# A change to a kernel

A Trainium2 kernel in Tile. Each change is traced through the code before it is run; then its result is given, and at the end why.

## The inputs

From the reference program:

~~~python
D_MODEL = 2048
BATCH = 1
SEQ = 256
DEPTH = 1
HEAD_DIM = 128
H_A = 4
H_B = 6
H_C = 6
N_HEADS = H_A + H_B + H_C
H_SOFT = H_B + H_C
MIX_WIDTH = N_HEADS * HEAD_DIM
N_BRANCH = 3
D_FF = -(-(8 * D_MODEL) // (3 * 256)) * 256
Q_BLOCK = 128
MOBA_BLOCK = 256
MOBA_TOPK = 3
MOBA_Q_CHUNK = 32
DILATIONS = ((128, 1), (512, 4), (2048, 16))
BAND_BLOCK = 128
N_BUCKETS = 32
MAX_DISTANCE = 2048
RMS_EPS = 1e-6
NEG_INF = -1e30
kernel_name = 'hybrid_sb_moba_dilated_block'
_drawn_inputs = setup_inputs
def setup_inputs(seed: int = 0) -> dict:
    key = jax.random.key(seed)
    ks = jax.random.split(key, 11)
    def nrm(k, shape, s):
        return jax.random.normal(k, shape, jnp.float32) * s
    return {
        'x': nrm(ks[0], (BATCH, SEQ, D_MODEL), 1.0),
        'g_mix': 1.0 + nrm(ks[1], (DEPTH, D_MODEL), 0.02),
        'w_in': nrm(ks[2], (DEPTH, D_MODEL, 3 * MIX_WIDTH + N_BRANCH * D_MODEL), D_MODEL ** -0.5),
        'q_gain': 1.0 + nrm(ks[3], (DEPTH, H_SOFT, HEAD_DIM), 0.02),
        'k_gain': 1.0 + nrm(ks[4], (DEPTH, H_SOFT, HEAD_DIM), 0.02),
        'w_branch': nrm(ks[5], (DEPTH, MIX_WIDTH, D_MODEL), (MIX_WIDTH / N_BRANCH) ** -0.5),
        'w_out': nrm(ks[6], (DEPTH, D_MODEL, D_MODEL), D_MODEL ** -0.5),
        'g_ffn': 1.0 + nrm(ks[7], (DEPTH, D_MODEL), 0.02),
        'w_gu': nrm(ks[8], (DEPTH, D_MODEL, 2 * D_FF), D_MODEL ** -0.5),
        'w_down': nrm(ks[9], (DEPTH, D_FF, D_MODEL), D_FF ** -0.5),
        'rel_bias': nrm(ks[10], (N_BUCKETS, H_SOFT), 0.5),
    }
def setup_inputs(seed=0):
    import zlib
    import numpy as np
    out = dict(_drawn_inputs(seed))
    spreads = {}
    factors = {'g_mix': 5.4, 'q_gain': 8.0, 'k_gain': 8.0, 'g_ffn': 4.011}
    for name, (base, spread) in spreads.items():
        noise = np.random.default_rng([zlib.crc32(name.encode()), seed]).standard_normal(out[name].shape)
        drawn = base * np.exp(spread * noise) if base else spread * noise
        out[name] = __import__('jax').numpy.asarray(drawn.astype(out[name].dtype))
    for name, factor in factors.items():
        out[name] = (out[name] * factor).astype(out[name].dtype)
    return out
~~~

## The kernel

This version passes the check below. Parts that the changes do not touch are left out, as marked.

~~~python
from contextlib import ExitStack, nullcontext
import numpy as np
import concourse.bass as bass
import concourse.tile as tile
from concourse import mybir
from concourse._compat import with_exitstack
F32 = mybir.dt.float32
F32R = mybir.dt.float32r
U16 = mybir.dt.uint16
AF = mybir.ActivationFunctionType
ALU = mybir.AluOpType
AX = mybir.AxisListType
PSUM = bass.MemoryType.PSUM
DRAM = bass.MemoryType.DRAM
P = 128
D = 2048
S = 256
NT = S // P
KT = D // P
HD = 128
H_A, H_B, H_C = 4, 6, 6
NH = H_A + H_B + H_C
H_SOFT = H_B + H_C
D_FF = 5632
NF = D_FF // P
NB = 512
EPS = 1e-6
SCALE = HD ** -0.5
N_BUCKETS = 32
MAX_DISTANCE = 2048
NEG = -1e30
NDIST = 3 * P - 1
def distance_tables():
# ... lines 34 to 44 left out
    extra = np.concatenate([np.tile(causal, (H_B, 1)), np.tile(dilated, (H_C, 1))])
    return onehot, extra.astype(np.float32)
@with_exitstack
def hybrid_block(ctx: ExitStack, tc: tile.TileContext, x, w_in, w_branch, w_out, w_gu, w_down, rel_bias,
# ... lines 49 to 51 left out
    consts = ctx.enter_context(tc.tile_pool(name="consts", bufs=1))
    small = ctx.enter_context(tc.tile_pool(name="small", bufs=2))
    acc = ctx.enter_context(tc.tile_pool(name="acc", bufs=2, space=PSUM))
    tr = ctx.enter_context(tc.tile_pool(name="tr", bufs=2, space=PSUM))
    pat = ExitStack()
    att = pat.enter_context(tc.tile_pool(name="att", bufs=1, space=PSUM))
    dram = ctx.enter_context(tc.tile_pool(name="dram", bufs=1, space=DRAM))
    consts.tile([P, 276], F32, name="fill")
    fac = consts.tile([P, P], F32, name="fac")
    nc.scalar.dma_start(fac, factors)
    g1, g2 = fac[:, 0:KT], fac[:, KT:2 * KT]
    q_gain, k_gain = (fac[:, 2 * KT + i * H_SOFT:2 * KT + (i + 1) * H_SOFT] for i in range(2))
    ident = consts.tile([P, P], F32, name="ident")
    nc.gpsimd.memset(ident, 0.0)
    tc.keep_in_program_order(nc.gpsimd.affine_select(out=ident, in_=ident, compare_op=ALU.not_equal, fill=1.0, base=0,
                                                     pattern=[[-1, P]], channel_multiplier=1))
    def pool(stack, name, side, bufs=1):
        return stack.enter_context(tc.tile_pool(name=name, bufs=bufs, side=side, reuse_waits="tile"))
    h2_stack, ph1, pm, pgx = ExitStack(), ExitStack(), ExitStack(), ExitStack()
    LINE = 512
    pool(ctx, "rim", "right").tile([P, (LINE - 32) // 4], F32, name="rim")
    wpool = pool(ctx, "wpool", "right", 5)
    scratch = pool(ctx, "scratch", "right", 12)
    gx = pool(pgx, "gx", "right", 2)
    def half_kb(dt=F32):
        return scratch.tile([P, NB], dt, name="sc")
    turn = ["ps", "qs"]
    def banks():
        turn.reverse()
        return [acc.tile([P, NB], F32, name=turn[1]) for _ in range(2)]
    def fetch(dst, src):
        tc.keep_in_program_order(nc.sync.dma_start(dst, src))
    def split(hi, lo, src, pin=False):
        cast, rest = nc.scalar.copy(hi, src), nc.vector.tensor_sub(lo, src, hi.bitcast(F32))
        if pin:
            tc.keep_in_program_order(cast)
            tc.keep_in_program_order(rest)
        return cast, rest
    def block(w, k, col0):
        return w[col0 // NB, k // 2]
    def raw_weights(w, row0, c, col0):
        raw = wpool.tile([P, 2, NB], F32, name="w_raw", bufs=4)
        return raw, nc.sync.dma_start(raw, block(w, row0 // P + c, col0))
    def weights(w, row0, k0, nk, col0, there=()):
        for i, c in enumerate(range(k0, nk, 2)):
            raw = there[i] if i < len(there) else raw_weights(w, row0, c, col0)[0]
            hi = wpool.tile([P, 2, NB], F32R, name="w_hi")
            lo = wpool.tile([P, 2, NB], F32R, name="w_lo")
            split(hi, lo, raw)
            for k in range(2):
                yield c + k, hi[:, k, :], lo[:, k, :]
    stages, slow_stages = [], []
    def advance(queue):
        while queue:
            try:
                next(queue[0])
                return
            except StopIteration:
                queue.pop(0)
    def finish_stages(queue):
        while queue:
            advance(queue)
    def project(acts, k0, w, row0, nk, col0, ps=None, done=0, there=(), last=1):
        ps = ps or banks()
        held = []
        for k, w_hi, w_lo in weights(w, row0, done, nk, col0, there):
            if k:
                advance(stages)
            if k % 2 == 0 and k:
                advance(slow_stages)
            held.append((k, w_hi, w_lo))
            if k < nk - last or k == nk - 1:
                for t in range(NT):
                    for kk, hi, lo in held:
                        product(ps[t], *acts.plain(t, k0 + kk), hi, lo, kk == 0, kk == nk - 1)
                held = []
        return ps
    def woven(w):
        return w.rearrange("p (a b) -> p b a", a=2)
    def product(ps, ah, al, wh, wl, start=False, stop=False):
        how = dict(skip_group_check=True)
        wh, wl = woven(wh), woven(wl)
        nc.tensor.matmul(ps, ah, wh, start=start, stop=False, **how)
        nc.tensor.matmul(ps, ah, wl, start=False, stop=False, **how)
        nc.tensor.matmul(ps, al, wh, start=False, stop=stop, **how)
    def rsqrt_mean(dst, ss, n, cols):
        for _ in rsqrt_parts(dst, ss, n, cols):
            pass
    def rsqrt_parts(dst, ss, n, cols, after=nullcontext, done=None):
        v = small.tile([P, cols], F32, name=f"rs_v{cols}")
        nc.vector.tensor_scalar(v, ss, 1.0 / n, EPS, op0=ALU.mult, op1=ALU.add)
        y = small.tile([P, cols], F32, name=f"rs_y{cols}")
# ... lines 144 to 148 left out
        if done is not None:
            done.append(last)
        yield
        t = small.tile([P, cols], F32, name=f"rs_t{cols}")
# ... lines 153 to 158 left out
    def transpose4(src):
        pt = tr.tile([P, 4, P], F32, name="tr")
        for i in range(4):
            nc.tensor.transpose(pt[:, i, :], src[:, i * P:(i + 1) * P], ident)
        return pt
    class Columns:
        def __init__(self, pl, name, nk):
            self.hi, self.lo = (pl.tile([P, nk, S], F32R, name=f"{name}_{n}") for n in ("hi", "lo"))
        def put(self, c, t, src):
            k, q = slice(4 * c, 4 * c + 4), slice(t * P, (t + 1) * P)
            split(self.hi[:, k, q], self.lo[:, k, q], src)
        def plain(self, t, k):
            return self.hi[:, k, t * P:(t + 1) * P], self.lo[:, k, t * P:(t + 1) * P]
    def sums(t0, t1, pin=False):
        a11, a12, a21, a22 = (a[:, 2 * kh:2 * kh + 2, :] for a in (t0, t1) for kh in range(2))
        first = nc.vector.tensor_sub(a22, a21, a22)
        if pin:
            tc.keep_in_program_order(first)
        nc.vector.tensor_sub(a21, a11, a21)
        nc.vector.tensor_sub(a11, a22, a11)
        nc.vector.tensor_add(a12, a12, a11)
    SUM_AT = {3: (1, 0), 5: (1, 1), 6: (0, 0), 7: (0, 1)}
    class Sums:
        def __init__(self, pl, name, wc, alloc=True):
            self.wc, self.name, self.s = wc, name, {}
            if alloc:
                for c in wc:
                    self.place(pl, c)
        def place(self, pl, c):
            self.s[c] = [pl.tile([P, 4, S], F32R, name=f"{self.name}_s{n}{c}") for n in ("hi", "lo")]
        def put_sums(self, c, t0, t1, whole=None):
            sums(t0, t1)
            if whole is not None:
                split(*self.s[c], whole)
            else:
                for t, a in enumerate((t0, t1)):
                    split(*[x[:, :, t * P:(t + 1) * P] for x in self.s[c]], a)
        def form(self, f, c, j):
            if f in SUM_AT:
                kh, t = SUM_AT[f]
                return [x[:, 2 * kh + j, t * P:(t + 1) * P] for x in self.s[c]]
            return self.plain(*{1: (0, 4 * c + j), 2: (0, 4 * c + 2 + j), 4: (1, 4 * c + 2 + j)}[f])
    class Chunks(Sums):
        def __init__(self, pl, name, n, wc, alloc=True):
            super().__init__(pl, name, wc, False)
            self.t = {}
            if alloc:
                for c in range(n):
                    self.place(pl, c)
        def place(self, pl, c):
            if c in self.wc:
                super().place(pl, c)
                self.t[c] = [[pl.tile(sh, F32R, name=f"{self.name}_{t}{n}{c}") for n in ("hi", "lo")]
                             for t, sh in enumerate(([P, 4, P], [P, 2, P]))]
            else:
                self.t[c] = [pl.tile([P, 4, S], F32R, name=f"{self.name}_{n}{c}") for n in ("hi", "lo")]
        def put(self, c, t, src):
            if c in self.wc:
                split(*self.t[c][t], src[:, 2:4] if t else src)
            else:
                split(*[x[:, :, t * P:(t + 1) * P] for x in self.t[c]], src)
        def plain(self, t, k):
            c, i = k // 4, k % 4
            if c in self.wc:
                return [x[:, i - 2 if t else i] for x in self.t[c][t]]
            return [x[:, i, t * P:(t + 1) * P] for x in self.t[c]]
    class Both(Sums):
        def __init__(self, pl, cols, wc):
            super().__init__(pl, "b", wc)
            self.plain = cols.plain
    WC = (0, 1)
    def load(w, k, col0, pl=None):
        raw = pl.tile([P, 2, NB], F32, name="g_raw", bufs=6 if pl is gx else 4) if pl else wpool.tile([P, 2, NB], F32, name="w_raw", bufs=4)
        (nc.sync.dma_start if w is w_down else fetch)(raw, block(w, k, col0))
        return raw
    def parts(src):
        hi = wpool.tile([P, 2, NB], F32R, name="w_hi")
        lo = wpool.tile([P, 2, NB], F32R, name="w_lo")
        with tc.issue_after(fence.pop().ins) if fence else nullcontext():
            split_last[:] = split(hi, lo, src)
        advance(stages)
        split_count[0] += 1
        if split_count[0] % 2:
            advance(slow_stages)
        return hi, lo
    split_count = [0]
    doubled = []
    split_last, fence = [], []
    def snapshot(ps):
        sb = half_kb()
        nc.scalar.copy(sb, ps)
        return sb
    def add_into(dsts, srcs):
        for d, a in zip(dsts, srcs):
            tc.keep_in_program_order(nc.vector.tensor_add(d, d, a))
    def quarter(acts, w, kh, col0):
        return [load(w, 4 * c + 2 * kh, col0, gx) for c in acts.wc]
    def begin_pair(acts, w, colA, colB):
        b11, b12 = (quarter(acts, w, 0, col0) for col0 in (colA, colB))
        p11 = [parts(b) for b in b11]
        u = [gx.tile([P, 2, NB], F32, name="u") for _ in acts.wc]
        for a, b, d in zip(b11, b12, u):
            nc.vector.tensor_add(d, a, b)
        b21 = quarter(acts, w, 1, colA)
        return p11, b12, u, b21, [parts(b) for b in (u if w is w_gu else b21)]
    def project_pair(acts, w, colA, colB, begun=None, nxt=None, by_dma=False):
        cols = (colA, colB)
        X, Y = banks()
        Z, V = others()
        def form(ps, f, srcs, start, stop, split=False):
            for i, c in enumerate(acts.wc):
                wh, wl = srcs[i] if split else parts(srcs[i])
                for j in range(2):
                    product(ps, *acts.form(f, c, j), wh[:, j], wl[:, j], start and i + j == 0,
                            stop and i + j == len(acts.wc))
        def rest(n, k, p0, p1, start=False, stop=False, raw=None):
            wh, wl = parts(raw or load(w, k, cols[n]))
            for t, ps in ((1, p1), (0, p0)):
                for j in range(2):
                    product(ps, *acts.plain(t, k + j), wh[:, j], wl[:, j], bool(start and t == 1 and j == 0), stop and j == 1)
        ks = [k for c in range(KT // 4) if c not in acts.wc for k in (4 * c, 4 * c + 2)]
        p11, b12, u, b21, second = begun or begin_pair(acts, w, colA, colB)
        form(X, 1, p11, True, True, True)
        if w is w_gu:
            tc.keep_in_program_order(nc.scalar.copy(Y, X))
            form(Z, 5, second, True, True, True)
            doubled[:] = [tc.keep_in_program_order(nc.scalar.copy(V, Z))]
            form(Y, 2, b21, False, False)
        else:
            s1 = snapshot(X)
            form(Y, 2, second, True, False, True)
            form(Z, 5, u, True, True)
            z5 = snapshot(Z)
        plain = [load(w, k, colB) for k in ks[:2]]
        b22 = quarter(acts, w, 1, colB)
        if by_dma:
            for d, a in zip(b12, b22):
                nc.gpsimd.dma_start(d, a, accum_op=ALU.add)
        rest(1, ks[0], Z, V, start=w is not w_gu, raw=plain[0])
        rest(1, ks[1], Z, V, raw=plain[1])
        add_into(u, b22)
        form(X, 6, u, False, True)
        for d, a in zip(u, b21):
            nc.gpsimd.dma_start(d, a, accum_op=ALU.add)
        x2 = snapshot(X)
        rest(1, ks[2], Z, V)
# ... lines 305 to 308 left out
        rest(1, ks[3], Z, V, stop=True)
        c22 = half_kb()
        if w is w_gu:
            nc.vector.tensor_sub(c22, V, x3)
# ... lines 313 to 315 left out
        form(Z, 3, b22, False, True)
        c12 = half_kb()
        nc.vector.tensor_sub(c12, Z, x2)
        for k in ks[:2]:
# ... lines 320 to 324 left out
        if w is w_gu:
            return (Y, X, c12, c22), ahead
        c11 = half_kb()
        nc.vector.tensor_add(c11, Y, s1)
        return (c11, X, c12, c22), ahead
    def idle(n):
        nothing = tr.tile([P, NB], F32, name="tr")
        for _ in range(n):
            tc.keep_in_program_order(nc.tensor.matmul(nothing.rearrange("p (n q) -> p n q", q=P), zeros,
                                                      zeros[:, None, :].to_broadcast([P, NB // P, P]),
                                                      start=True, stop=True))
    x1 = dram.tile([NT, P, D], F32, name="x1")
    p1 = pool(ph1, "p1", "left")
    o_raw = p1.tile([P, NH, S], F32, name="o_raw")
    h = Columns(p1, "h", KT)
    hs = Both(p1, h, WC)
    pa = pool(pat, "pa", "left", 2)
    zeros = half_kb(F32R)[:, :P]
    nc.vector.memset(zeros.bitcast(F32), 0.0)
    def load_x(c, queue):
        xc = [half_kb() for _ in range(NT)]
        for t in range(NT):
            queue(xc[t], x[t * P:(t + 1) * P, c * NB:(c + 1) * NB])
        return xc
    def to_h(acts, src, c, t, g, by_scalar=False):
        pt = transpose4(src)
        tmp = half_kb().rearrange("p (k q) -> p k q", k=4)
        if by_scalar:
            for i in range(4):
                nc.scalar.activation(tmp[:, i], pt[:, i], AF.Copy, scale=g[:, 4 * c + i:4 * c + i + 1])
        else:
            nc.vector.tensor_mul(tmp, pt, g[:, 4 * c:4 * c + 4, None].to_broadcast([P, 4, P]))
        acts.put(c, t, tmp)
        return tmp
    def squares(xc, dst, c, pin=False):
        for t in range(NT):
            sq = nc.scalar.activation(half_kb(), xc[t], AF.Square, accum_out=dst[:, t, c:c + 1])
            if pin:
                tc.keep_in_program_order(sq)
    ss1 = small.tile([P, NT, 2], F32, name="ss1", bufs=1)
    rstd = small.tile([P, NT], F32, name="rstd", bufs=1)
    gq = consts.tile([P, H_SOFT], F32, name="gq")
# ... lines 367 to 369 left out
    for c in range(2, 4):
        whole[c] = gx.tile([P, NT, 4, P], F32, name="g_raw", bufs=6)
    columns = {c: [whole[c][:, t] for t in range(NT)] for c in range(4)}
    raws = [wpool.tile([P, 2, NB], F32, name="w_raw", bufs=4) for _ in range(2)]
# ... lines 374 to 382 left out
    for k in (4, 6):
        raw, issue = raw_weights(w_in, 0, k, V0)
        tc.keep_in_program_order(issue)
        there.append(raw)
    for c in range(2, 4):
        fetch(whole[c], across[c])
    def next_columns(c, t):
        col, g = columns[c][t], g1[:, 4 * c:4 * c + 4]
        if c == 3:
            for i in range(4):
                nc.scalar.activation(col[:, i], col[:, i], AF.Copy, scale=g[:, i:i + 1])
        else:
            nc.vector.tensor_mul(col, col, g[:, :, None].to_broadcast([P, 4, P]))
        h.put(c, t, col)
    def first_columns(t, n, w):
        k = slice(n, n + w)
        c = columns[0][t][:, k]
        nc.vector.tensor_mul(c, c, g1[:, k, None].to_broadcast([P, w, P]))
        nc.scalar.copy(h.hi[:, k, t * P:(t + 1) * P], c)
    def low_part(t, n):
        q, k = slice(t * P, (t + 1) * P), slice(n, n + 2)
        nc.vector.tensor_sub(h.lo[:, k, q], columns[0][t][:, k], h.hi[:, k, q].bitcast(F32))
    ps0 = banks()
    his, los = ([wpool.tile([P, 2, NB], F32R, name=f"w_{n}") for _ in range(2)] for n in ("hi", "lo"))
    W_HI, W_LO = ([t[k // 2][:, k % 2] for k in range(4)] for t in (his, los))
    RAW = [raws[k // 2][:, k % 2] for k in range(4)]
    how = dict(skip_group_check=True, stop=False)
    def high(k):
        nc.scalar.copy(W_HI[k], RAW[k])
    def low(k):
        nc.vector.tensor_sub(W_LO[k], RAW[k], W_HI[k].bitcast(F32))
    def high_high(t, k):
        nc.tensor.matmul(ps0[t], h.plain(t, k)[0], woven(W_HI[k]), start=k == 0, **how)
    def high_low(t, k):
        nc.tensor.matmul(ps0[t], h.plain(t, k)[0], woven(W_LO[k]), start=False, **how)
    def low_high(t, k):
        nc.tensor.matmul(ps0[t], h.plain(t, k)[1], woven(W_HI[k]), start=False, **how)
# ... lines 420 to 455 left out
    def rest_of_x():
        for c in range(2, 4):
            for t in range(NT):
                next_columns(c, t)
                yield
    def load_rows():
        for t in range(NT):
            for n in range(2):
                rows.append(gx.tile([P, 2 * NB], F32, name="g_raw", bufs=6))
                fetch(rows[-1], x[t * P:(t + 1) * P, 2 * n * NB:2 * (n + 1) * NB])
                yield
    def squares_of_rows():
        for i, row in enumerate(rows):
            yield
            tc.keep_in_program_order(nc.scalar.activation(row, row, AF.Square,
                                                          accum_out=ss1[:, i // 2, i % 2:i % 2 + 1]))
    def scale_late(gate, c, b):
        sst = small.tile([P, NT], F32, name="sst", bufs=1)
        nc.vector.tensor_reduce(sst, ss1, op=ALU.add, axis=AX.X)
        rsqrt_mean(rstd, sst, D, NT)
        for _ in range(8):
            yield
        v = heads["v", 0]
        for t in range(NT):
            tc.keep_in_program_order(nc.scalar.activation(v[:, t, :], v[:, t, :], AF.Copy, scale=rstd[:, t:t + 1]))
            yield
        keep_gate(c, b, gate)
        tc.keep_in_program_order(nc.scalar.preload_act_table_set("natural_log_exp_and_others"))
        yield
    def sums_of_h():
        for c in WC:
            sums(*columns[c], True)
            yield
            for t in range(NT):
                split(*[x[:, :, t * P:(t + 1) * P] for x in hs.s[c]], columns[c][t])
                yield
    stages.append(rest_of_x())
    before = pa.tile([P, P], F32, name="before", bufs=1)
    nc.gpsimd.memset(before, 1.0)
    nc.gpsimd.affine_select(out=before, in_=before, compare_op=ALU.is_gt, fill=0.0, base=0,
                            pattern=[[1, P]], channel_multiplier=-1)
    neg_after = pa.tile([P, P], F32, name="neg_after", bufs=1)
    nc.gpsimd.memset(neg_after, -1.0)
    nc.gpsimd.affine_select(out=neg_after, in_=neg_after, compare_op=ALU.is_gt, fill=0.0, base=0,
                            pattern=[[-1, P]], channel_multiplier=1)
    neg_ones = pa.tile([P, P], F32, name="neg_ones", bufs=1)
    nc.gpsimd.memset(neg_ones, -1.0)
    vec = dram.tile([H_SOFT, NDIST], F32, name="vec")
    def parameters():
        nc.vector.tensor_mul(gq, q_gain, k_gain)
        nc.vector.tensor_scalar(gq, gq, SCALE, None, op0=ALU.mult)
        yield
        oh_sb, ex_sb, rb_sb = (half_kb() for _ in range(3))
        fetch(oh_sb[:N_BUCKETS, :NDIST], onehot)
        fetch(ex_sb[:H_SOFT, :NDIST], extra)
# ... lines 511 to 513 left out
        pb = tr.tile([P, 4 * P], F32, name="tr")
        nc.tensor.matmul(pb[:H_SOFT, :NDIST], rb_sb[:N_BUCKETS, :H_SOFT], oh_sb[:N_BUCKETS, :NDIST], start=True, stop=True)
        nc.vector.tensor_add(ex_sb[:H_SOFT, :NDIST], ex_sb[:H_SOFT, :NDIST], pb[:H_SOFT, :NDIST])
        nc.gpsimd.dma_start(vec, ex_sb[:H_SOFT, :NDIST])
        yield
    stages.append(parameters())
    stages.append(load_rows())
    def backwards(a):
        return a[..., ::-1]
    W0, W1 = 2 * S, 2 * P
    def diag_blocks(a):
        return (a[:, 0:W0].rearrange("p (h q) -> p h q", h=2)[:, :, 0:P],
                a[:, W0:W0 + W1].rearrange("p (h q) -> p h q", h=2))
    def finish(h0, po):
        nc.scalar.copy(o_raw[:, h0:h0 + 2, :], po)
    def stick_breaking(hl, qT, kT, v):
        z = att.tile([P, 2 * NB], F32, name="att")
# ... lines 531 to 536 left out
        l = pa.tile([P, n], F32, name="p", bufs=1)
# ... lines 538 to 540 left out
        sp = pa.tile([P, n], F32, name="pT", bufs=1)
# ... lines 542 to 550 left out
        c = att.tile([P, 2 * NB], F32, name="att")
# ... lines 552 to 562 left out
        po = tr.tile([P, 2, S], F32, name="tr")
# ... lines 564 to 569 left out
    def softmax_pair(h0, hl, qT, kT, v, bias):
        s = att.tile([P, 2 * NB], F32, name="att")
# ... lines 572 to 577 left out
        p = pa.tile([P, n], F32, name="p", bufs=1)
# ... lines 579 to 582 left out
        st = pa.tile([P, 3, 4], F32, name="sm_st")
        nc.vector.tensor_reduce(st[:, 0, 0:2], p[:, 0:W0].rearrange("p (h k) -> p h k", h=2), op=ALU.max,
                                axis=AX.X, negate=True)
        nc.vector.tensor_reduce(st[:, 0, 2:4], p[:, W0:n].rearrange("p (h k) -> p h k", h=2), op=ALU.max,
                                axis=AX.X, negate=True)
        spans = [slice(0, S), slice(S, W0), slice(W0, W0 + P), slice(W0 + P, n)]
        for j, sl in enumerate(spans):
            nc.scalar.activation(p[:, sl], p[:, sl], AF.Exp, bias=st[:, 0, j:j + 1], accum_out=st[:, 1, j:j + 1])
        nc.vector.reciprocal(st[:, 2, :], st[:, 1, :])
        for j, sl in enumerate(spans):
            nc.vector.tensor_scalar(p[:, sl], p[:, sl], st[:, 2, j:j + 1], None, op0=ALU.mult)
        for _ in range(5):
            yield
        pT2 = pa.tile([P, 6 * P], F32, name="pT", bufs=1)
        pTs = [pT2[:, :3 * P], pT2[:, 3 * P:]]
        for i in range(2):
            pt = tr.tile([P, 4 * P], F32, name="tr")
            nc.tensor.transpose(pt[:, 0:P], p[:, W0 + i * P:W0 + (i + 1) * P], ident)
            nc.tensor.transpose(pt[:, P:2 * P], p[:, i * S:i * S + P], ident)
            nc.tensor.transpose(pt[:, 2 * P:3 * P], p[:, i * S + P:(i + 1) * S], ident)
            nc.scalar.copy(pTs[i].rearrange("p (b q) -> p b q", b=3),
                           backwards(pt[:, :3 * P].rearrange("p (b q) -> p b q", b=3)))
            yield
        yield
        po = tr.tile([P, 2, S], F32, name="tr")
# ... lines 608 to 612 left out
    def rows_to_columns(g, sbs, dst):
        for i in (0, 2, 3):
            tc.keep_in_program_order(nc.scalar.activation(sbs[i], sbs[i], AF.Copy, scale=rstd[:, i % NT:i % NT + 1]))
            if i != 2:
                yield
        if g:
            ss = pa.tile([P, 4 * NT * 2], F32, name="ss", bufs=1)
            for i, sb in enumerate(sbs):
                junk = half_kb()
                for hd in range(4):
                    cols = slice(hd * HD, (hd + 1) * HD)
                    tc.keep_in_program_order(nc.scalar.activation(junk[:, cols], sb[:, cols], AF.Square,
                                                                  accum_out=ss[:, 4 * i + hd:4 * i + hd + 1]))
                    if hd % 2:
                        yield
            rr = pa.tile([P, 4 * NT * 2], F32, name="rr", bufs=1)
            rsqrt_mean(rr, ss, HD, 4 * NT * 2)
            yield
        for i, sb in enumerate(sbs):
            if g:
                sb3 = sb.rearrange("p (h d) -> p h d", h=4)
                nc.vector.tensor_mul(sb3, sb3, rr[:, 4 * i:4 * i + 4, None].to_broadcast([P, 4, HD]))
            yield
            j, t = divmod(i, NT)
            pt = transpose4(sb)
            d = dst[j][:, :, t * P:(t + 1) * P]
            if j:
                nc.scalar.copy(d, pt)
            elif g:
                hs = 4 * g - H_A
                nc.vector.tensor_mul(d, backwards(pt), gq[:, hs:hs + 4, None].to_broadcast([P, 4, P]))
            else:
                nc.scalar.activation(d, pt, AF.Copy, scale=SCALE)
        yield
    def attention(g, qT, kT, v):
        biases = []
        if g:
            for hl in (0, 2):
                bias = pa.tile([P, 2, S], F32, name="bias")
                nc.gpsimd.dma_start(bias, bass.AP(tensor=vec.tensor, offset=vec.offset + (4 * g - H_A + hl) * NDIST,
                                                  ap=[[1, P], [NDIST, 2], [1, S]]))
                biases.append(bias)
        for hl in (0, 2):
            if g:
                yield from softmax_pair(4 * g + hl, hl, qT, kT, v, biases[hl // 2])
            else:
                yield from stick_breaking(hl, qT, kT, v)
            yield
    gate_mem = dram.tile([3, 4, NT, P, NB], F32, name="gate_mem")
    def keep_gate_rows(c, b, t, src, pin=False):
        gt = half_kb()
        op = nc.scalar.activation(gt, src, AF.Sigmoid, scale=rstd[:, t:t + 1])
        if pin:
            tc.keep_in_program_order(op)
        nc.gpsimd.dma_start(gate_mem[b, c, t], gt)
    def keep_gate(c, b, srcs):
        for t in range(NT):
            keep_gate_rows(c, b, t, srcs[t])
    def gates_late(which):
        for at in which:
            keep_gate_rows(*at, True)
            yield
    heads = {}
    def keep_v(g, ps):
        if g == 2:
            v = o_raw[:, 12:16, :].rearrange("p h q -> p (h q)").rearrange("p (t n) -> p t n", t=NT)
        else:
            if g == 1:
                finish_stages(slow_stages)
            v = pa.tile([P, NT, NB], F32, name="v", bufs=1)
        heads["v", g] = v
        for t in range(NT):
            if g:
                nc.scalar.activation(v[:, t, :], ps[t], AF.Copy, scale=rstd[:, t:t + 1])
            else:
                nc.scalar.copy(v[:, t, :], ps[t])
    def attend(g):
        slow_stages.append(attention(g, *heads["qk", g], heads["v", g]))
    def keep_qk(g, q0, q1, k0, k1):
        sbs = [q0, half_kb(), k0, k1]
        nc.scalar.activation(sbs[1], q1, AF.Copy, scale=rstd[:, 1:2])
        heads["qk", g] = qkT = [pa.tile([P, 4, S], F32, name=f"{n}T") for n in "qk"]
        if g:
            stages.append(rows_to_columns(g, sbs, qkT))
        else:
            slow_stages.append(rows_to_columns(g, sbs, qkT))
            attend(g)
    chunks = [(c, b) for c in range(4) for b in range(3)]
    units = [("v", 0), ("gate", chunks[0]), ("qk", 0), ("qk", 1), ("vv", (1, 2)), ("qk", 2), ("qk", 3)]
    units += [("vg", (3, chunks[1]))] + [("gates", chunks[i:i + 2]) for i in range(2, len(chunks), 2)]
    def gate_col(c, b):
        return 3 * NH * HD + b * D + c * NB
    def pair_of(kind, what):
        if kind == "qk":
            return hs, w_in, what * NB, NH * HD + what * NB
        if kind == "gates":
            return hs, w_in, gate_col(*what[0]), gate_col(*what[1])
        if kind == "vv":
            return hs, w_in, V0 + what[0] * NB, V0 + what[1] * NB
        if kind == "vg":
            return hs, w_in, V0 + what[0] * NB, gate_col(*what[1])
    def in_turn():
        turn.reverse()
        return [acc.tile([P, NB], F32, name=turn[1]) for _ in range(2)]
    def beside():
        return [acc2.tile([P, NB], F32, name=n) for n in "zv"]
    def split_o(k0):
        for k, steps in ((k0, 12), (k0 + 4, 4)):
            for _ in range(steps):
                yield
            split(o.hi[:, k:k + 4, :], o.lo[:, k:k + 4, :], o_raw[:, k:k + 4, :], True)
    others = in_turn
    ahead = None
    for (kind, what), after in zip(units, units[1:] + [(None, None)]):
        if kind == "gates" and what[0] == chunks[8]:
            finish_stages(slow_stages)
            pat.close()
            acc2 = ctx.enter_context(tc.tile_pool(name="acc2", bufs=1, space=PSUM))
            others = beside
            o = Columns(pool(ph1, "o", "left"), "o", NH)
        if kind == "gates" and what[0] in (chunks[8], chunks[10]):
            stages.append(split_o(0 if what[0] == chunks[8] else NH // 2))
        nxt = pair_of(*after)
        if kind in ("qk", "gates", "vv", "vg"):
            ps, ahead = project_pair(*pair_of(kind, what), ahead, nxt, others is in_turn)
            if others is in_turn:
                turn.reverse()
        else:
            ps = project(h, 0, w_in, 0, KT, V0 + what * NB if kind == "v" else gate_col(*what),
                         *((ps0, 4, there) if (kind, what) == ("v", 0) else ()))
            ahead = begin_pair(*nxt) if nxt else None
        finish_stages(stages)
        if (kind, what) == ("v", 0):
            keep_v(0, ps)
            stages.append(squares_of_rows())
            slow_stages.append(sums_of_h())
        elif kind == "vv":
            keep_v(1, ps[:2])
            keep_v(2, ps[2:])
            attend(1)
        elif kind == "qk":
            if what == 3:
                finish_stages(slow_stages)
                attend(2)
            keep_qk(what, *ps)
        elif kind == "vg":
            keep_v(3, ps[:2])
            keep_gate(*what[1], ps[2:])
            attend(3)
        elif kind == "gate":
            stages.append(scale_late([snapshot(ps[t]) for t in range(NT)], *what))
        else:
            (c0, b0), (c1, b1) = what
            keep_gate_rows(c0, b0, 1, ps[1])
            late = gates_late([(c0, b0, 0, ps[0]), (c1, b1, 0, ps[2]), (c1, b1, 1, ps[3])])
            if slow_stages:
                finish_stages([late])
            else:
                stages.append(late)
    pgx.close()
    tc.keep_in_program_order(nc.scalar.preload_act_table_set("natural_log_exp_and_others"))
    m = Columns(pool(pm, "pm", "right"), "m", KT)
    def to_m(c, srcs):
        for t in range(NT):
            m.put(c, t, transpose4(srcs[t]))
            yield
    for c in range(4):
        ms = [half_kb() for _ in range(NT)]
        for b, (k0, nk) in enumerate(((0, H_A), (H_A, H_B), (H_A + H_B, H_C))):
            gt = [half_kb() for _ in range(NT)]
            for t in range(NT):
                nc.gpsimd.dma_start(gt[t], gate_mem[b, c, t])
            ps = project(o, k0, w_branch, k0 * P, nk, c * NB)
            for t in range(NT):
                if b == 0:
                    nc.vector.tensor_mul(ms[t], ps[t], gt[t])
                else:
                    nc.vector.tensor_mul(gt[t], ps[t], gt[t])
                    nc.vector.tensor_add(ms[t], ms[t], gt[t])
        stages.append(to_m(c, ms))
    finish_stages(stages)
    ph1.close()
    pe = pool(ctx, "pe", "left")
    h2 = Chunks(pool(h2_stack, "h2p", "left"), "h", KT // 4, WC)
    def next_h(c, xc):
        hs = []
        for t in range(NT):
            hs.append(to_h(h2, xc[t], c, t, g2))
            yield
        if c in WC:
            h2.put_sums(c, *hs)
            yield
    ss2 = small.tile([P, NT, 4], F32, name="ss2", bufs=1)
    def keep_x1(c, ps, xc):
        for t in range(NT):
            nc.vector.tensor_add(xc[t], ps[t], xc[t])
            nc.gpsimd.dma_start(x1[t, :, c * NB:(c + 1) * NB], xc[t])
        squares(xc, ss2, c)
        stages.append(next_h(c, xc))
    gx = pool(h2_stack, "gx2", "left", 2)
    for c in range(4):
        xc = load_x(c, nc.gpsimd.dma_start)
        ps = project(m, 0, w_out, 0, KT, c * NB)
        if c == 3:
            ahead = begin_pair(h2, w_gu, 0, D_FF)
        keep_x1(c, ps, xc)
    pm.close()
    pr = pool(ctx, "pr", "right")
    gd = pool(ctx, "gd", "right", 4)
    planes = pool(h2_stack, "planes", "left", 2)
    rstd2 = small.tile([P, NT], F32, name="rstd2", bufs=1)
    def second_norm():
        sst2 = small.tile([P, NT], F32, name="sst2", bufs=1)
        nc.vector.tensor_reduce(sst2, ss2, op=ALU.add, axis=AX.X)
        while not doubled:
            yield
        behind = [doubled[0]]
        for i, _ in enumerate(rsqrt_parts(rstd2, sst2, D, NT, lambda: tc.issue_after(behind.pop().ins), fence)):
            for _ in range(6 if i else 4):
                yield
            behind.append(split_last[i])
        yield
        tc.keep_in_program_order(nc.scalar.preload_act_table_set("silu_and_others"))
        yield
    stages.append(second_norm())
    a_mem = dram.tile([NF // 4, P, 4, S], F32, name="a_mem")
    WD = (4, 6, 8)
    ORDER = [0, 1, 2, 4, 3, 6, 5, 8, 7, 9, 10]
    EARLY = 3
    a = Chunks(None, "a", NF // 4, WD, False)
    for c in ORDER[:EARLY]:
        a.place(pe, c)
    def keep_a(c, t, part):
        if c in ORDER[:EARLY]:
            a.put(c, t, part)
        else:
            nc.gpsimd.dma_start(a_mem[c, :, :, t * P:(t + 1) * P], part)
    def to_a(c, srcs):
        if c == D_FF // NB - 1:
            for t in range(NT):
                pt = transpose4(srcs[t])
                st = half_kb().rearrange("p (k q) -> p k q", k=4)
                nc.scalar.copy(st, pt)
                keep_a(c, t, st)
                yield
            return
        turned = []
        for t in range(NT):
            halves = planes.tile([P, 2, NB], U16, name="halves")
            with tc.issue_after(doubled[0].ins):
                nc.scalar.copy(halves, srcs[t].bitcast(U16).rearrange("p (n h) -> p h n", h=2))
            for _ in range(3 if t else 1):
                yield
            turned.append(planes.tile([P, 8, P], U16, name="turned"))
            sent = nc.scalar.dma_start_transpose(turned[t], halves.rearrange("p h n -> p (h n)"))
            if t:
                tc.keep_in_program_order(sent)
            yield
            yield
        for _ in range(4):
            yield
        for t in range(NT):
            st = half_kb()
            tc.keep_in_program_order(nc.scalar.copy(
                st.bitcast(U16).rearrange("p (k q h) -> p h k q", k=4, h=2),
                turned[t].rearrange("p (h k) q -> p h k q", h=2)))
            keep_a(c, t, st.rearrange("p (k q) -> p k q", k=4))
            yield
            yield
    for c in range(D_FF // NB):
        nxt = (h2, w_gu, (c + 1) * NB, D_FF + (c + 1) * NB) if c + 1 < D_FF // NB else None
        (g0, g1_, u0, u1), ahead = project_pair(h2, w_gu, c * NB, D_FF + c * NB, ahead, nxt)
        sg = [half_kb() for _ in range(NT)]
        for t, (g, u) in enumerate(((g0, u0), (g1_, u1))):
            nc.scalar.activation(sg[t], g, AF.Silu, scale=rstd2[:, t:t + 1])
            nc.vector.scalar_tensor_tensor(sg[t], u, rstd2[:, t:t + 1], sg[t], op0=ALU.mult, op1=ALU.mult)
        stages.append(to_a(c, sg))
    raw_a = {}
    def fetch_a(c):
        raw_a[c] = pr.tile([P, 4, S], F32, name="a_raw", bufs=2)
        nc.gpsimd.dma_start(raw_a[c], a_mem[c])
    def take_a(c):
        a.place(pd, c)
        raw = raw_a[c]
        if c in WD:
            t0, t1 = (raw[:, :, t * P:(t + 1) * P] for t in range(NT))
            split(*a.t[c][0], t0, True)
            yield
            split(*a.t[c][1], t1[:, 2:4], True)
            yield
            sums(t0, t1, True)
            yield
            split(*a.s[c], raw, True)
        else:
            split(*a.t[c], raw, True)
        yield
    h2_stack.close()
    pd = pool(ctx, "pd", "left")
    rest_at = dict(zip(ORDER[EARLY:], (0, 8, 12, 19, 24, 29, 35, 42)))
    def take_rest():
        step = 0
        fetch_a(ORDER[EARLY])
        fetch_a(ORDER[EARLY + 1])
        for i, c in enumerate(ORDER[EARLY:]):
            while step < rest_at[c]:
                step += 1
                yield
            for _ in take_a(c):
                step += 1
                yield
            if i + 2 < len(rest_at):
                fetch_a(ORDER[EARLY + i + 2])
    stages.append(take_rest())
    def sums_again(c, room):
        raw = pr.tile([P, 4, S], F32, name="a_raw", bufs=2)
        nc.gpsimd.dma_start(raw, a_mem[c])
        for _ in range(4):
            yield
        sums(*(raw[:, :, t * P:(t + 1) * P] for t in range(NT)), True)
        yield
        split(*a.t[room], raw, True)
        a.s[c] = a.t[room]
        yield
    def down_pair(c0, mine, spare, queues, sevenths, again={}):
        own = dict(zip(((0, 0), (1, 0), (0, 1), (1, 1)), mine()))
        begun = set()
        xc = {}
        for t in range(NT):
            for n in range(2):
                xc[t, n] = half_kb()
                nc.gpsimd.dma_start(xc[t, n], x1[t, :, c0 + n * NB:c0 + (n + 1) * NB])
        def into(ps, lhs, wh, wl, last=False):
            for j in range(2):
                product(ps, *lhs(j), wh[:, j], wl[:, j], id(ps) not in begun, last and j == 1)
                begun.add(id(ps))
        def rest(c, n, kh, last=False):
            k = 4 * c + 2 * kh
            wh, wl = parts(load(w_down, k, c0 + n * NB))
            for t in range(NT):
                into(own[t, n], lambda j: a.plain(t, k + j), wh, wl, last)
        def form(ps, f, c, src, last=False):
            wh, wl = parts(src)
            into(ps, lambda j: a.form(f, c, j), wh, wl, last)
        def seven(c, f1, f5, f6, f7, last):
            def quarter(kh, n):
                return load(w_down, 4 * c + 2 * kh, c0 + n * NB, gd)
            b11 = quarter(0, 0)
            form(f1, 1, c, b11, last)
            yield bool(again)
            b12 = quarter(0, 1)
            u = gd.tile([P, 2, NB], F32, name="u", bufs=1)
            tc.keep_in_program_order(nc.vector.tensor_add(u, b11, b12))
            form(f5, 5, c, u, last)
            yield bool(again)
            b22 = quarter(1, 1)
            nc.vector.tensor_add(u, u, b22)
            if not again:
                form(f6, 6, c, u, last)
# ... lines 971 to 982 left out
                return
            nc.gpsimd.dma_start(b12, b22, accum_op=ALU.add)
            form(f6, 6, c, u, last)
            b21 = quarter(1, 0)
            if last:
                tc.keep_in_program_order(nc.vector.tensor_add(u, u, b21))
            else:
                nc.gpsimd.dma_start(u, b21, accum_op=ALU.add)
            yield True
            form(own[0, 1], 3, c, b22)
# ... lines 993 to 999 left out
        def combine(f1, f5, f6, f7):
            s1 = snapshot(f1)
            nc.vector.tensor_add(xc[0, 0], xc[0, 0], s1)
            nc.vector.tensor_add(s1, f6, s1)
            s3 = half_kb()
            nc.vector.tensor_add(s3, f7, s1)
            s5 = snapshot(f5)
            yield
            nc.vector.tensor_add(xc[1, 0], xc[1, 0], s3)
            nc.vector.tensor_sub(s1, s5, s1)
            nc.vector.tensor_add(xc[0, 1], xc[0, 1], s1)
            nc.vector.tensor_sub(s3, s5, s3)
            nc.vector.tensor_add(xc[1, 1], xc[1, 1], s3)
            yield
        def by_sevens():
            f = spare()
            for c in sevenths:
                yield from seven(c, *f, c == sevenths[-1])
            yield from combine(*f)
        sevens = by_sevens()
        plain = [(c, n, kh) for c in ORDER if c not in sevenths for kh in range(2) for n in range(2)]
        if not again:
            for i, at in enumerate(plain[:-4]):
                rest(*at)
                if i >= 6:
                    next(sevens, None)
        steps = iter(plain[:-4] if again else [])
        for now in sevens:
            at = next(steps, None) if now else None
            if at:
                rest(*at)
                if at[0] in again and at[1:] == (1, 1):
                    stages.append(sums_again(again[at[0]], at[0]))
        for at in steps:
            rest(*at)
        for n in range(2):
            for kh in range(2):
                rest(plain[-1][0], n, kh, kh == 1)
            for t in range(NT):
                for half in range(2):
                    n0 = half * (NB // 2)
                    cols = slice(n0, n0 + NB // 2)
                    y = xc[t, n]
                    nc.vector.tensor_add(y[:, cols], own[t, n][:, cols], y[:, cols])
                    queues[half].dma_start(
                        out[t * P:(t + 1) * P, c0 + n * NB + n0:c0 + n * NB + n0 + NB // 2], y[:, cols])
    def in_acc():
        return banks() + banks()
    def elsewhere():
        return [acc2.tile([P, NB], F32, name=n) for n in "zv"] + [tr.tile([P, NB], F32, name="tr") for _ in range(2)]
    down_pair(0, in_acc, elsewhere, (nc.scalar, nc.gpsimd), WD)
    down_pair(2 * NB, elsewhere, in_acc, (nc.scalar, nc.sync), WD + (3, 5), {0: 3, 1: 5})
_INS = ["x", "w_in", "w_branch", "w_out", "w_gu", "w_down", "rel_bias"]
def by_blocks(w):
    rows, columns = w.shape[1:]
    w = w[0].reshape(rows // (2 * P), 2, P, columns // NB, NB // 2, 2)
    w = w.transpose(3, 0, 2, 1, 5, 4)
    return np.ascontiguousarray(w).reshape(columns // NB, rows // (2 * P), P, 2, NB)
def kernel(**inputs):
    import concourse.bacc as bacc
    from concourse.bass_utils import run_bass_kernel_spmd
    nc = bacc.Bacc("TRN2", target_bir_lowering=False, num_devices=1, dynamic_dma_scratch_size=4096)
    given = {name: np.ascontiguousarray(inputs[name]) for name in _INS}
    for name in ("w_in", "w_branch", "w_out", "w_gu", "w_down"):
        given[name] = by_blocks(given[name])
    given["onehot"], given["extra"] = distance_tables()
# ... lines 1066 to 1071 left out
    for name, a in given.items():
        arrays[f"in_{name}"] = a
        args.append(nc.dram_tensor(f"in_{name}", a.shape, mybir.dt.from_np(a.dtype), kind="ExternalInput").ap())
    args.append(nc.dram_tensor("out_0", (1, S, D), F32, kind="ExternalOutput").ap())
# ... lines 1076 to 1080 left out
~~~

## The check

Each version is built for the chip and then run in the instruction-level simulator with its race detector on. The run must end, and the outputs must be finite and agree with the reference within bounds. A version can fail by a data race, a semaphore race, a deadlock, NaN or inf, wrong values, a read of memory that it has not written, or a refusal by the build. The simulator fills memory that was never written with NaN and refuses most reads of bytes that still belong to an earlier tile. Tile gives a tile its slot at its first write; tiles of one tag take their slots in the order in which the code first writes them, while other ready work may be reordered; a deadlock over slots is found when the kernel is built.

## Change 1, to the kernel above

~~~diff
--- before.py
+++ after.py
@@ -772,10 +772,39 @@
     pgx.close()
     tc.keep_in_program_order(nc.scalar.preload_act_table_set("natural_log_exp_and_others"))
     m = Columns(pool(pm, "pm", "right"), "m", KT)
+    planes1 = pool(ph1, "planes1", "left", 2)
+    def apart(src):
+        halves = planes1.tile([P, 2, NB], U16, name="halves")
+        tc.keep_in_program_order(nc.scalar.copy(halves, src.bitcast(U16).rearrange("p (n h) -> p h n", h=2)))
+        return halves
+    def send(halves):
+        turned = planes1.tile([P, 8, P], U16, name="turned")
+        tc.keep_in_program_order(nc.scalar.dma_start_transpose(turned, halves.rearrange("p h n -> p (h n)")))
+        return turned
+    def join(turned):
+        st = half_kb()
+        tc.keep_in_program_order(nc.scalar.copy(
+            st.bitcast(U16).rearrange("p (k q h) -> p h k q", k=4, h=2),
+            turned.rearrange("p (h k) q -> p h k q", h=2)))
+        return st.rearrange("p (k q) -> p k q", k=4)
+    def steps(n):
+        for _ in range(n):
+            yield
     def to_m(c, srcs):
-        for t in range(NT):
+        turned = []
+        for t in range(NT):
+            yield from steps(2 * t + 1)
+            halves = apart(srcs[t])
+            yield
+            turned.append(send(halves))
+        yield from steps(5)
+        for t in range(NT):
+            m.put(c, t, join(turned[t]))
+            yield from steps(3 if t == 0 else 1)
+    def to_m_by_products(c, srcs):
+        for t in range(NT):
+            yield
             m.put(c, t, transpose4(srcs[t]))
-            yield
     for c in range(4):
         ms = [half_kb() for _ in range(NT)]
         for b, (k0, nk) in enumerate(((0, H_A), (H_A, H_B), (H_A + H_B, H_C))):
@@ -789,8 +818,14 @@
                 else:
                     nc.vector.tensor_mul(gt[t], ps[t], gt[t])
                     nc.vector.tensor_add(ms[t], ms[t], gt[t])
-        stages.append(to_m(c, ms))
+        if c < 3:
+            stages.append(to_m(c, ms))
+        else:
+            slow_stages.append(to_m_by_products(c, ms))
+    xc = load_x(0, nc.gpsimd.dma_start)
+    ps = project(m, 0, w_out, 0, KT, 0)
     finish_stages(stages)
+    finish_stages(slow_stages)
     ph1.close()
     pe = pool(ctx, "pe", "left")
     h2 = Chunks(pool(h2_stack, "h2p", "left"), "h", KT // 4, WC)
@@ -811,8 +846,9 @@
         stages.append(next_h(c, xc))
     gx = pool(h2_stack, "gx2", "left", 2)
     for c in range(4):
-        xc = load_x(c, nc.gpsimd.dma_start)
-        ps = project(m, 0, w_out, 0, KT, c * NB)
+        if c:
+            xc = load_x(c, nc.gpsimd.dma_start)
+            ps = project(m, 0, w_out, 0, KT, c * NB)
         if c == 3:
             ahead = begin_pair(h2, w_gu, 0, D_FF)
         keep_x1(c, ps, xc)
~~~

### Trace

1. The hunks, in order.
   - Hunk 1 opens `planes1` (left side, in `ph1`, bufs 2, tags `halves` and `turned`). It adds `apart`, `send`, `join` and `steps`, rewrites `to_m` around a transposing DMA on the ACT queue, and adds `to_m_by_products` with the PE transpose.
   - Hunk 2 queues `to_m` on `stages` for c = 0..2 and `to_m_by_products` on `slow_stages` for c = 3. The load of x chunk 0 and the first `w_out` projection move ahead of `finish_stages(stages)` and `ph1.close()`, and `finish_stages(slow_stages)` is added.
   - Hunk 3 skips the load and the projection for c = 0 in the later loop.

2. Space: does `planes1` fit? Each `halves` is 2·512·2 = 2048 B and each `turned` is 8·128·2 = 2048 B, so two of each make 8192 B.
   - Left at that moment: `o_raw` 16384, `h` 32768, `hs` 16384, `o` 32768, `planes1` 8192, total 106496. `pa` is already closed by `pat.close()`.
   - Right: `rim` 480, `wpool` 16384 + 20480 + 20480 = 57344, `scratch` 24576, `m` 32768, total 115168. `pgx` is closed before `m`. The sum is 221664.
   - The passing kernel later holds on the left `pe` 24576, `h2` 2·14336 + 2·8192 = 45056, `gx2` 24576 + 8192 = 32768 and `planes` 8192, total 110592. On the right it holds 480 + 57344 + 24576 + `pr` 8192 + `gd` (16384 + 4096) = 111072. That sum is also 221664.
   - `consts` and `small` are common to both. The new point equals a peak that already builds, byte for byte, so space closes.

3. Pool nesting: `planes1` is entered in `ph1` after `o`, and `ph1.close()` unwinds it first. `pe` and `h2p` open on the left only afterwards. No read of `planes1`, `o` or `h` is coded after the close, because both queues are emptied just before it.

4. Operands of `apart`, `send` and `join`.
   - `src.bitcast(U16)` turns an F32 `[P, 512]` into 1024 halfwords. The rearranged view `[P, 2, 512]` matches `halves`.
   - The transpose takes `[128, 1024]` into `[128, 8, 128]`: 2-byte data, SBUF destination, 128 partitions, issued from ACT. The Trainium skill's page on DMA requires a 2-byte dtype, an HWDGE issuer, an SBUF destination and a partition count that is a multiple of 16.
   - ScalarE computes in fp32, which holds every 16-bit integer exactly, so the halves survive both copies.
   - In `turned`, block h·4 + k holds half h of columns 128k..128k+127. `join` writes it to `(k q h)`, so `st[p, k, q]` is `src[q, 128k + p]`, the layout of `transpose4`. All 1024 halfwords of `st` are written before `split` reads them.

5. Can two transposing streams overlap? All the new ones are issued from ACT, and `to_a` also uses `nc.scalar.dma_start_transpose`. The named hazard in the same skill page is two different streams; here there is one. None of the gpsimd DMAs transposes. This closes.

6. When does each chunk of `m` get coded, against its first read?
   - `to_m` has yields 1 + 1 (t = 0), 3 + 1 (t = 1), 5, 3, 1. Advance 2 does `apart` 0, advance 3 `send` 0, advance 6 `apart` 1, advance 7 `send` 1, advance 12 puts t = 0, advance 15 puts t = 1, and advance 16 ends and starts the next generator in the same call.
   - One c of the branch loop advances `stages` 3 + 5 + 5 = 13 times. At c = 0 only the leftover `late` is there. c = 1 gives `to_m(0)` advances 1..13.
   - At c = 2 advances 1 and 2 are its 14 and 15, the third ends it and begins `to_m(1)`, and the thirteenth is `to_m(1)` number 11. At c = 3 advances 1..4 are 12..15, the fifth begins `to_m(2)`, and the thirteenth is its number 9.
   - In the `w_out` projection k = 1 is `to_m(2)` number 10, k = 3 puts t = 0 (number 12), k = 6 puts t = 1 (number 15), and k = 7 ends it. Chunk 2 is first read at k = 8. Chunks 0 and 1 are complete before the call.

7. Chunk 3 sits on `slow_stages`. Is anything ahead of it? `finish_stages(slow_stages)` runs at `chunks[8]`, and nothing is appended after that, since `attend(3)` came at `vg`. So the generator is alone.
   - It advances at k = 2 (bare yield), k = 4 (put t = 0, yield) and k = 6 (put t = 1, ends). Chunk 3 is first read at k = 12. Inside `project` the advances stand before `product` for that k, so RAW edges go the right way.

8. Does the scratch ring of 12 run dry? Take the code-order live set.
   - At c = 2: `ms(1)` 2 until its second `apart`, `ms(2)` 2, a pair `gt` 2, one `st`, at most 7.
   - At c = 3: `ms(2)` lives until advance 10 of that c, giving `ms(2)` 2, `ms(3)` 2, `gt` 2 and perhaps `st` 1, total 7.
   - In the `w_out` projection: `xc` 2, `ms(3)` 2 until k = 6, `st` 1, total 5. Every count stays under 12, so first writes in code order always find a slot.

9. Could pinned ACT work close a cycle with `halves` or `turned`?
   - The generators run one after another in one queue. `halves` of `to_m(1)` waits for transposes coded in `to_m(0)`. `turned` of `to_m(1)` waits for `join` of `to_m(0)`, whose advances 12 and 15 are coded before `to_m(1)` starts.
   - The pinned `apart` waits on the VectorE add for `ms`, which waits on the preceding branch products and on weight splits coded earlier. Every wait points back in code order, so no cycle forms.

10. PSUM: the sequence of `banks()` calls is unchanged, twelve branch projections and then `w_out`. `transpose4` uses a `tr` bank, separate from the open accumulators in `acc`, so it clears no written-bits there. Its slot is freed by the `split`, coded immediately after. The VectorE subtraction has one PSUM input and one SBUF input, which is legal.

11. Names and the last hunk.
   - `steps` in `split_o` and in `down_pair` are locals of those functions, so `to_m` sees the function.
   - `xc` and `ps` for c = 0 are bound by the moved lines, and `keep_x1(0, ps, xc)` reads them with nothing rebinding them between. `w_out` column 0 is passed, equal to `c * NB`. Chunk 0 of x is loaded once.
   - `next_h(0)` is still appended only after `h2` exists.

12. Weighing: no fault was found. The riskiest new access is the read of `m` chunk 2 in the `w_out` projection while its transposes are still queued; it is closed by `m.put(c, t, join(turned[t]))` being coded at k = 3 and k = 6, before k = 8. Space is tight but equals an existing peak. The forecast is that the version passes.

Verdict before the run: it passes the check (chance of passing: 88 in 100).

### Result

The version passed the check. It also gave the right result on a Trainium2 chip.

## Why change 1 passed

A near version deadlocked:

~~~text
DeadlockException: Deadlock detected!
Tile turned_5525 (needed by I-5526, InstDmaTransposeAnt from kernel.py::781) is waiting for a slot of tag 'turned' (without tag= or offset=, a tile's tag is its name) of pool 'planes1' (bufs=2); all of that tag's slots are held by turned_5339, turned_5451.
Tile w_hi_5722 (needed by I-5724, InstTensorCopy from kernel.py::85) is waiting for a slot of tag 'w_hi' (without tag= or offset=, a tile's tag is its name) of pool 'wpool' (bufs=5); all of that tag's slots are held by w_hi_5632, w_hi_5650, w_hi_5668, w_hi_5686, w_hi_5704.
[cut]
~~~

From that version to this one (the hunks that bear on the fault; 2 others are left out):

~~~diff
--- before.py
+++ after.py
@@ -787,26 +788,22 @@
             turned.rearrange("p (h k) q -> p h k q", h=2)))
         return st.rearrange("p (k q) -> p k q", k=4)
-    def rest_for(n):
+    def steps(n):
         for _ in range(n):
             yield
     def to_m(c, srcs):
-        if c == 3:
-            for t in range(NT):
-                m.put(c, t, transpose4(srcs[t]))
-                yield
-            return
-        yield
-        first = yield from send(srcs[0])
-        yield from rest_for(5)
-        second = yield from send(srcs[1])
-        yield from rest_for(4)
-        m.put(c, 0, join(first))
-        later.append((c, 1, second))
-        yield
-    later = []
-    def to_m_late(c, t, turned):
-        yield from rest_for(3)
-        m.put(c, t, join(turned))
-        yield
+        turned = []
+        for t in range(NT):
+            yield from steps(2 * t + 1)
+            halves = apart(srcs[t])
+            yield
+            turned.append(send(halves))
+        yield from steps(5)
+        for t in range(NT):
+            m.put(c, t, join(turned[t]))
+            yield from steps(3 if t == 0 else 1)
+    def to_m_by_products(c, srcs):
+        for t in range(NT):
+            yield
+            m.put(c, t, transpose4(srcs[t]))
     for c in range(4):
         ms = [half_kb() for _ in range(NT)]
@@ -822,8 +819,12 @@
                     nc.vector.tensor_mul(gt[t], ps[t], gt[t])
                     nc.vector.tensor_add(ms[t], ms[t], gt[t])
-        if later:
-            stages.append(to_m_late(*later.pop()))
-        stages.append(to_m(c, ms))
+        if c < 3:
+            stages.append(to_m(c, ms))
+        else:
+            slow_stages.append(to_m_by_products(c, ms))
+    xc = load_x(0, nc.gpsimd.dma_start)
+    ps = project(m, 0, w_out, 0, KT, 0)
     finish_stages(stages)
+    finish_stages(slow_stages)
     ph1.close()
     pe = pool(ctx, "pe", "left")
~~~

The place most easily broken is the two-slot tag `turned`. Each of chunks 0 to 2 of `m` takes both slots, and the ACT work is pinned with `tc.keep_in_program_order`, so a slot must be freed by a `join` coded before the next `turned` write that needs it. In this version one `to_m` generator sends both tiles and then runs `m.put(c, t, join(turned[t]))` for both. `stages` is emptied generator by generator, so both joins of chunk c precede the first `send` of chunk c + 1.

The near version moved the second join into `to_m_late`, appended only after the branch loop body. The near version's `send` is not printed. With one yield in it before the transpose, thirteen advances per c give this: at c = 3 `to_m(1)` runs `later.append((c, 1, second))` on advance 4. `to_m(2)`, already queued, starts on advance 5, sends its first tile on 7, and asks for its second on 13. The join of chunk 1's second tile is coded only afterwards.

The message fits: `turned_5525` waits while `turned_5339` and `turned_5451` hold both slots, likely chunk 1's second tile and chunk 2's first. The `w_hi` wait likely follows from that stall. The deciding rule, that a tile's first write needs a free slot and that a read held behind that write by pinned ACT work cannot free one, comes from the check's statement, the message and the pins.

The trace in hindsight. Step 9 decided it: "`turned` of `to_m(1)` waits for `join` of `to_m(0)`, whose advances 12 and 15 are coded before `to_m(1)` starts". Steps 6 and 7 supply its counts, and recounting gives the same: put at advances 12 and 15, end at 16, chunk 2 complete at k = 6 before k = 8, chunk 3 at k = 6 before k = 12. Step 2's two sums of 221664 also recount. The pass settles the space that step 2 left at an existing peak and the scratch ring of step 8. That step 8 leaves out `zeros` leans on callers of `idle` that are not printed.

To carry over. When a change spreads a tile's write and its last read over generators in a queue, count the advances and check that the read freeing each slot is coded before the next same-tag write that needs it.
